# A change to a kernel

A Trainium2 kernel in raw Bass. Each change is traced through the code before it is run; then its result is given, and at the end why.

## The inputs

From the reference program:

~~~python
D_MODEL = 1024
BATCH = 1
SEQ = 256
DEPTH = 1
HEAD_DIM = 64
N_BRANCH = 4
BRANCH_WIDTH = D_MODEL // 2
SWA_HEADS = BRANCH_WIDTH // HEAD_DIM
SWA_KV_HEADS = SWA_HEADS // 4
SWA_WINDOW = 128
SWA_BLOCK = 128
CONV_CH = BRANCH_WIDTH
CONV_WIDTH = 31
FOX_HEADS = BRANCH_WIDTH // HEAD_DIM
FOX_QBLOCK = 128
FOX_FGATE_BIAS = 3.0
MOBA_HEADS = BRANCH_WIDTH // HEAD_DIM
MOBA_BLOCK = 256
MOBA_TOPK = 3
MOBA_QCHUNK = 128
D_FF = 2816
FFN_CONV_WIDTH = 3
REL_BUCKETS = 32
REL_MAX_DIST = 128
N_BIAS_HEADS = SWA_HEADS + MOBA_HEADS
EPS = 1e-6
NEG = -1e30
IN_SIZES = (
    SWA_HEADS * HEAD_DIM, SWA_KV_HEADS * HEAD_DIM, SWA_KV_HEADS * HEAD_DIM,
    2 * CONV_CH,
    FOX_HEADS * HEAD_DIM, FOX_HEADS * HEAD_DIM, FOX_HEADS * HEAD_DIM, FOX_HEADS,
    MOBA_HEADS * HEAD_DIM, MOBA_HEADS * HEAD_DIM, MOBA_HEADS * HEAD_DIM,
    N_BRANCH * D_MODEL,
)
D_IN = sum(IN_SIZES)
IN_SPLITS = tuple(int(s) for s in np.cumsum(IN_SIZES)[:-1])
CHUNK = 64
Q_BLOCK = 128
X_HEADS = 4
def setup_inputs(seed=0):
    out = dict(first_inputs(seed))
    for name, value in second_inputs(seed + 1).items():
        if name != "x":
            out[name + "_2"] = value
    return out
def setup_inputs(seed=0):
    import zlib
    import numpy as np
    out = dict(_drawn_inputs(seed))
    spreads = {}
    factors = {'sinks': 3.907,
     'lambda_k2_2': 3.256,
     'xattn_norm_g_2': 5.12,
     'mem_norm_g_2': 5.295,
     'b_gu_2': 47.185,
     'b_down_2': 54.216,
     'final_norm_g_2': 7.928,
     'ffn_norm_g_2': 6.332,
     'b_router_2': 8.0}
    for name, (base, spread) in spreads.items():
        noise = np.random.default_rng([zlib.crc32(name.encode()), seed]).standard_normal(out[name].shape)
        drawn = base * np.exp(spread * noise) if base else spread * noise
        out[name] = __import__('jax').numpy.asarray(drawn.astype(out[name].dtype))
    for name, factor in factors.items():
        out[name] = (out[name] * factor).astype(out[name].dtype)
    return out
~~~

## The kernel

This version passes the check below. Parts that the changes do not touch are left out, as marked.

~~~python
import math
from contextlib import ExitStack
import concourse.bass as bass
import numpy as np
from concourse import mybir
F32 = mybir.dt.float32
F32R = mybir.dt.float32r
I32 = mybir.dt.int32
ALU = mybir.AluOpType
ACT = mybir.ActivationFunctionType
AX = mybir.AxisListType
P = 128
S = 256
TT = S // P
D = 1024
KT = D // P
BR = D // 2
BT = BR // P
# ... lines 19 to 27 left out
EPS1, EPS2 = 1e-6, 1e-5
# ... lines 29 to 47 left out
SLOT = 2048
RING = 4
HIGHS = 3
# ... lines 51 to 63 left out
    half = ROT // 2
# ... lines 65 to 112 left out
class Done:
    def __init__(self, handle, by=1):
        self.handle, self.by, self.count, self.at = handle, by, 0, {}
    def step(self, *name):
        self.count += self.by
        if name:
            self.at[name] = self.count
        return self.handle, self.by
    def mark(self, *name):
        self.at[name] = self.count
    def last(self):
# ... lines 124 to 129 left out
    def wait_ge(self, done, value):
        if self.passed.get(done, 0) < value:
            self.passed[done] = value
            self.engine.wait_ge(done.handle, value)
class Banks:
# ... lines 135 to 138 left out
        self.idle, self.until = list(range(8)), [[] for _ in range(8)]
    def take(self, q, name, place=0):
        b = self.idle.pop(place)
        for done, step in self.until[b]:
            q.wait_ge(*done[step])
        self.of[name] = b
    def give(self, name, *until):
        b = self.of[name]
        self.until[b] = until
        self.idle.append(b)
class Split:
    def __init__(self, hi, lo):
        self.hi, self.lo = hi, lo
# ... lines 152 to 155 left out
def hybrid_moe_program(nc, a, out, const_cols):
    ctx = ExitStack()
    with ctx:
        def sem(name):
            return ctx.enter_context(nc.semaphore(name))
        pe, act, dve, pool = (Done(sem(n)) for n in ("pe_done", "act_done", "dve_done", "pool_done"))
# ... lines 162 to 173 left out
        def at(name, col, n, parts=P, dt=F32):
# ... lines 175 to 178 left out
        CONST, COLS = 0, -(-n_const // 8) * 8 + 64
        X = COLS + 4 * P
        H = X + KT * S
        HH = H + KT * S
        RSTD = HH + KT * S
# ... lines 184 to 189 left out
        const_sb = at("const_sb", CONST, n_const)
        cols_sb = at("cols_sb", COLS, 4 * P)
# ... lines 192 to 194 left out
        hs = Split(tiles(rounded("h_hi", HH, KT * S), KT), tiles(rounded("h_lo", H, KT * S), KT))
        rstd, mean_sb = at("rstd", RSTD, S), at("mean", RSTD + S, S)
# ... lines 197 to 200 left out
        banks = Banks()
        def bank(name):
            return bank_t[banks.of.get(name, 0)]
        sm_at = [SML]
        def small(name, n, parts=P, dt=F32):
            col = sm_at[0]
# ... lines 207 to 212 left out
        ident, ones = C("ident"), C("ones")
        rows = [
# ... lines 215 to 224 left out
        col_at, n_rows = {}, []
# ... lines 226 to 232 left out
        def col(name, i=0):
            return cols_sb[:, col_at[name] + i:col_at[name] + i + 1]
# ... lines 235 to 247 left out
        gain12, gain_sq = small("gain12", KT), small("gain_sq", KT)
# ... lines 249 to 256 left out
        YT = AR + 2560
        yt = tiles(at("yt", YT, 16 * S), 16)
# ... lines 259 to 268 left out
        def split_area(name, n, view):
            c = free[0]
            full = area(name, n)
# ... lines 272 to 278 left out
        KINDS = ("swa", "moba", "fox")
# ... lines 280 to 317 left out
        MIX = free[0]
        mix = tiles(area("mix", KT * S), KT)
        mix_s = Split(tiles(rounded("mix_hi", HH, KT * S), KT), tiles(rounded("mix_lo", MIX, KT * S), KT))
# ... lines 321 to 373 left out
        units, split_at = {}, {}
        def unit(name, transfers, split=True):
# ... lines 376 to 397 left out
        def memory_unit(i):
            columns(("ckv", i), w_ckv, i * 256)
        MIX_ORDER = (1, 0, 3, 2)
        for n in MIX_ORDER:
            for half in range(2):
                w_br, cs = a["w_br"][0, n], slice(half * 512, (half + 1) * 512)
# ... lines 404 to 447 left out
        high_r = [rounded(f"high{i}", HIGH0 + i * SLOT, SLOT) for i in range(HIGHS)]
        slot_of = {}
        def full_of(name):
            return slot_f[slot_of.get(name, "ring0")]
        def parts_of(name):
            return Split(high_r[split_at[name] % HIGHS], slot_r[slot_of.get(name, "ring0")])
        def landed(name):
            return slot_in[slot_of.get(name, "ring0")][("unit", name)]
# ... lines 456 to 466 left out
        YT_AT = {"swa": 0, "conv": 4, "fox": 8, "moba": 12}
# ... lines 468 to 489 left out
        def tensor_program(e):
            q = Waits(e)
            def matmul(o, lhs, rhs, start, stop):
                return e.matmul(o, lhs, rhs, start=start, stop=stop, skip_group_check=True)
# ... lines 494 to 497 left out
            def turn(name, src, ready, by):
                for i in range(4):
# ... lines 500 to 502 left out
                    for j in range(2):
                        for t in range(TT):
                            last = e.transpose(b[:, j * S + t * P:j * S + (t + 1) * P],
# ... lines 506 to 552 left out
            def memory_unit(i, between=None):
                if i < 4:
                    project(("ckv", i), ms, lambda k: pool["mem split", k], (act, ("ckv", i)), between=between)
                else:
                    project_tokens(("ckv", i), ms, lambda k: pool["mem split", k], (act, ("ckv", i)), between=between)
            q.wait_ge(*first_in["first"])
            turn("x", xin, lambda i: x_ins[i]["x"], lambda i: act if i % 2 else dve)
            def turn_rows(name, groups):
                banks.take(q, name)
                for t in groups:
                    r = n_rows[t]
                    q.wait_ge(*rows_ins[t]["rows"])
                    m = e.transpose(bank(name)[:, t * P:t * P + r], rows_sb[0:r, t * P:(t + 1) * P], ident[0:r, 0:r])
                m.then_inc(*pe.step(name))
                banks.give(name, (dve, name))
            turn_rows("cols", (0,))
            banks.take(q, "token norms")
            q.wait_ge(*dve["token norms"])
# ... lines 571 to 580 stand in the diff
                b = bank(name)
                w = Split(*(tiles(t, KT) for t in (parts_of(name).hi, parts_of(name).lo)))
                for k in range(KT):
                    q.wait_ge(*dve["lo", name, 2 * k // KT])
                    thrice(b[:, 0:S], w[:, k, 0:P], hs[:, k, :], k == 0, k == KT - 1)
                for t in range(TT):
                    for k in range(KT):
                        m = thrice(b[:, S + t * P:S + (t + 1) * P], hs[:, k, t * P:(t + 1) * P], w[:, k, P:2 * P], k == 0,
                                   k == KT - 1)
                m.then_inc(*pe.step(*name))
                banks.give(name, (dve, "ka"), (act, "va"))
            def forget_gate():
                banks.take(q, "forget")
                q.wait_ge(*dve["wfc split"])
# ... lines 595 to 603 left out
            q.wait_ge(*rest_in["rest"])
# ... lines 605 to 612 left out
            q.wait_ge(*dve["forget rows"])
# ... lines 614 to 622 left out
            def scores(n):
                for kind in KINDS:
                    banks.take(q, ("scores", kind, n))
                q.wait_ge(*act["qa", 1])
                q.wait_ge(*dve["ka"])
                q.wait_ge(*act["qd", 1])
                q.wait_ge(*dve["kd", 1])
                q.wait_ge(*act["qc", 1])
                q.wait_ge(*dve["kc", 1])
                for kind, i in ((SWA, 0), (MOBA, 0), (FOX, 0), (MOBA, 1), (SWA, 1), (FOX, 1)):
                    pair, r = n // 2, half_of(kind, n)
                    qt, kt = {SWA: (qa[r, pair, :], ka[r, :]), MOBA: (qd[r, pair, :], kd[r, pair, :]),
                              FOX: (qc[r, pair, :], kc[r, pair, :])}[kind]
                    b, c = bank(("scores", kind, n)), PARTS[i]
                    qs, ks = ((slice(128, 256), slice(0, 256)), (slice(0, 128), slice(0, 128)))[i]
                    m = matmul(b[:, c], qt[:, qs], kt[:, ks], True, True)
                    if i:
                        m.then_inc(*pe.step("scores", kind, n))
                        banks.give(("scores", kind, n), (dve, ("biased", kind, n)))
# ... lines 642 to 649 left out
            def values(n):
# ... lines 651 to 657 left out
                for kind, kb in ((SWA, 0), (MOBA, 0), (FOX, 0), (MOBA, 1), (SWA, 1), (FOX, 1)):
# ... lines 659 to 663 left out
                    if kb:
                        matmul(o[:, 128:256], v, prob[kind][:, 256:384], False, True).then_inc(*pe.step("values", kind, n))
                    else:
                        matmul(o, v, prob[kind][:, 0:256], True, False)
                for kind in KINDS:
                    if n % 2:
                        banks.give(("heads", kind, pair), (dve, ("heads", kind, pair)))
            def conv_norm(s):
                if s in (16, 17):
                    name = ("conv mean", "conv variance")[s - 16]
                    banks.take(q, name)
                    src = (conv, conv_sq)[s - 16]
                    q.wait_ge(*(dve["conv taps"], act["conv squares"])[s - 16])
                    for c in range(BT):
                        m = matmul(bank(name)[:, 0:S], ones, src[:, c, :], c == 0, c == BT - 1)
# ... lines 679 to 685 stand in the diff
                    turn_probs(("probs", kind, n), score[kind], dve["normed", kind, n])
                last = n == 7
# ... lines 688 to 693 stand in the diff
            def memory_step(i):
                if i == 0:
                    turn("mem", memx, lambda i: mem_in["mem"], lambda i: act if i % 2 else dve)
                if i == 1:
                    for j in range(4):
                        sums("mem_g", memn, j)
            step = 0
            for n in MIX_ORDER:
                for half in range(2):
                    name = ("br", n, half)
                    w = Split(*(tiles(t, BT) for t in (parts_of(name).hi, parts_of(name).lo)))
                    for jj in range(2):
                        mixed = ("mix", n, half, jj)
                        banks.take(q, mixed)
                        for j in range(2):
                            for k in range(BT):
                                q.wait_ge(*pool["branch split", n, k // 2])
# ... lines 711 to 765 left out
            for i in range(2):
                project(("upool", i), hs, h_of("attn_g"), (act, ("upool", i)))
                if i == 0:
                    banks.take(q, ("final_g", "sums"))
                    q.wait_ge(*pool["squares", "final_g"])
                    matmul(bank(("final_g", "sums"))[:, 0:S], ones, x_sq[:, 0, :], True, True).then_inc(*pe.step("sums", "final_g"))
                    banks.give(("final_g", "sums"), (act, ("root", "final_g")))
            for head in range(DIFF_H):
# ... lines 774 to 777 left out
                for c, qs, ks in ((PARTS[0], slice(128, 256), slice(0, 256)), (PARTS[1], slice(0, 128), slice(0, 128))):
                    for m in range(2):
                        name, r = ("dscores", head, m), slice(m * HD, (m + 1) * HD)
                        last = matmul(bank(name)[:, c], uq[r, head, qs], uk[r, head, ks], True, True)
                        if c is PARTS[1]:
                            last.then_inc(*pe.step(*name))
                            banks.give(name, (act, ("dexp", head, m)))
            for i in range(2):
                project_tokens(("uv", i), hs, h_of("attn_g"), (act, ("uv", i)))
            for head in range(DIFF_H):
                turn_probs(("dprobs", head), dscore[head], dve["difference", head])
            wp = full_of("wpool")[:, 0:BT * P].rearrange("p (g n) -> p g n", g=BT)
            q.wait_ge(*landed("wpool"))
            for g in range(BT):
# ... lines 792 to 798 stand in the diff
                banks.take(q, name)
                q.wait_ge(*act["uv", head // 2])
                q.wait_ge(*act["dprobs", head])
                v = [uv[:, kb, head * P:(head + 1) * P] for kb in range(2)]
                matmul(bank(name)[:, 0:S], v[0], dprob[head][:, 0:256], True, False)
                matmul(bank(name)[:, 128:256], v[1], dprob[head][:, 256:384], False, True).then_inc(*pe.step(*name))
                banks.give(name, (dve, name))
            def head_sums():
                for head in range(DIFF_H):
                    name = ("dsquares", head)
                    banks.take(q, name)
                    q.wait_ge(*act["dsquares", head])
                    matmul(bank(name)[:, 0:S], ones, rot_tmp[head], True, True).then_inc(*pe.step(*name))
                    banks.give(name, (act, ("droot", head)))
# ... lines 813 to 819 left out
            for i in (0, 1):
                half_unit(("out2", i), mix_s, mix_ready, 1).then_inc(*pe.step("out2", i))
# ... lines 822 to 1090 left out
        def sync_program(e):
            q = Waits(e)
            e.dma_start(const_sb[:, 0:2 * P], a["consts"][:, 0:2 * P]).then_inc(*first_in.step("first"))
            for i in range(4):
                cs = slice(i * 256, (i + 1) * 256)
                e.dma_start(xin[:, :, cs], a["x"][0][:, cs].rearrange("(t p) d -> p t d", p=P)).then_inc(*x_ins[i].step("x"))
            idle = [(f"ring{i}", None) for i in range(RING)]
# ... lines 1098 to 1148 left out
            for r in range(4):
                t, cs = r // 2, slice(r % 2 * 512, (r % 2 + 1) * 512)
# ... lines 1151 to 1153 left out
        def gpsimd_program(e):
# ... lines 1155 to 1201 left out
            def split_branch(n):
                for half in range(2):
                    cs = slice(BT * n + 2 * half, BT * n + 2 * half + 2)
# ... lines 1205 to 1218 left out
            for i, n in enumerate(MIX_ORDER):
                if i < 3:
                    split_branch(MIX_ORDER[i + 1])
                for half in range(2):
                    for jj in range(2):
                        d0 = half * 4 + 2 * jj
# ... lines 1225 to 1278 left out
            q.wait_ge(*pe["pools", BT - 1])
            for i in range(2):
                for c in range(2):
                    for part in range(2):
                        r0 = (2 * c + part) * NE
                        e.dma_start(bias_in[i][r0:r0 + NE, :], a["b_gu_2"][0][:, i * D + c * 512:i * D + (c + 1) * 512]).then_inc(
# ... lines 1285 to 1287 left out
            q.wait_ge(*pool["squares", "ffn_g"])
            for c in range(2):
                rs = slice((2 * c + 1) * NE, (2 * c + 2) * NE)
                for i in range(2):
                    cs = slice(i * 512, (i + 1) * 512)
# ... lines 1293 to 1295 left out
                    e.tensor_tensor(bias_r[rs, cs], bias_in[i][rs, :], bias_r[rs, cs], ALU.subtract).then_inc(*pool.step("bias lo", c))
# ... lines 1297 to 1300 left out
            for n in range(NE):
# ... lines 1302 to 1305 left out
                if n == NE // 2:
                    e.dma_start(fg_row, a["final_norm_g_2"].rearrange("(o n) -> o n", o=1).broadcast_to([P, D])).then_inc(
                        *fg_in.step("fg"))
        def scalar_program(e):
            q = Waits(e)
# ... lines 1311 to 1326 stand in the diff
                q.wait_ge(*pe[step])
                if scale is None:
                    af(dst, src, ACT.Copy).then_inc(*act.step(*name))
                else:
                    af(dst, src, ACT.Copy, scale=scale).then_inc(*act.step(*name))
            def two_of(name):
                return tiles(bank(name)[:, :], 2)
            def squares(norm, dst, src, i, ready):
                q.wait_ge(*ready)
                af(dst[:, 2 * i:2 * i + 2, :], src[:, 2 * i:2 * i + 2, :], ACT.Square, scale=D ** -0.5).then_inc(
                    *act.step("square", norm, i))
            def root(norm, eps, over):
# ... lines 1339 to 1342 left out
                af(rstd, bank((norm, "sums"))[:, 0:S], ACT.Sqrt, bias=eps_col[eps]).then_inc(*act.step("root", norm))
            def round_h(norm, blocks=range(KT)):
                for k in blocks:
                    q.wait_ge(*dve["h", norm, k])
                    af(hs.hi[:, k, :], h[:, k, :], ACT.Copy).then_inc(*act.step("h hi", norm, k))
            def memory_unit(i):
                name = ("ckv", i)
                ahead(name)
                if i < 4:
                    evac(name, ck[:, 2 * i:2 * i + 2, :], two_of(name), name)
                else:
                    evac(name, cv[:, :, (i - 4) * 256:(i - 3) * 256], two_of(name), name)
            def load_rows(t):
                r = 0
                for _, src, n in rows[t]:
                    flat = src if len(src.shape) == 1 else src.rearrange("a b -> (a b)")
                    e.dma_start(rows_sb[r:r + n, t * P:(t + 1) * P], flat.rearrange("(r p) -> r p", p=P)).then_inc(
                        *rows_ins[t].step("rows"))
# ... lines 1361 to 1363 left out
            sqrt_table()
            load_rows(3)
            load_rows(2)
            q.wait_ge(*dve["token squares"])
            q.wait_ge(*dve["eps"])
# ... lines 1369 to 1378 stand in the diff
                name = ("ub", c)
                ahead(name)
                q.wait_ge(*pe[name])
                if c >= 2:
                    q.wait_ge(*dve["glu", c - 2])
                af(th_conv[c % 2], two_of(name)[:, 1, :], ACT.Tanh, scale=0.5).then_inc(*act.step("conv tanh", c))
            for i in range(2):
                ahead(("qa", i))
                evac(("qa", i), qa[:, 2 * i:2 * i + 2, :], two_of(("qa", i)), ("qa", i), HD ** -0.5)
            q.wait_ge(*dve["forget abs"])
            af(ez, ez, ACT.Exp, scale=-1.0).then_inc(*act.step())
            q.wait_ge(*act.last())
            af(ez, ez, ACT.Ln, bias=1.0).then_inc(*act.step("forget log"))
            ahead(("ka", 0))
# ... lines 1393 to 1410 left out
            def gates(i):
# ... lines 1412 to 1415 left out
                for j in range(2):
                    af(gate[:, 2 * i + j, :], two_of(name)[:, j, :], ACT.Tanh, bias=half_b[:, 2 * i + j:2 * i + j + 1],
                       scale=0.5).then_inc(*act.step("gz", i))
# ... lines 1419 to 1429 left out
            def round_branch(n):
                for half in range(2):
                    cs = slice(BT * n + 2 * half, BT * n + 2 * half + 2)
# ... lines 1433 to 1451 left out
            def memory_step(i):
                if i == 0:
                    for j in (1, 3):
                        evac(("mem", j), memt[:, 2 * j:2 * j + 2, :], two_of(("mem", j)), ("mem", j))
                elif i == 1:
                    for j in range(4):
                        squares("mem_g", memn, memt, j, (act if j % 2 else dve)["mem", j])
                else:
                    if i == 2:
                        root("mem_g", EPS2, "ln1_g")
                        q.wait_ge(*pe["mem", 3])
                    for k in MEM_STEPS[i - 2]:
                        q.wait_ge(*dve["h", "mem_g", k])
                        af(ms.hi[:, k, :], memn[:, k, :], ACT.Copy).then_inc(*act.step("mem hi", k))
            step = 0
            for i, n in enumerate(MIX_ORDER):
# ... lines 1468 to 1470 left out
                for half in range(2):
                    ahead(("br", n, half))
                    if i == 3:
                        for jj in range(2):
                            p = 2 * half + jj
                            q.wait_ge(*dve["merged", n, half, jj])
                            af(merged_s.hi[:, 2 * p:2 * p + 2, :], merged[:, 2 * p:2 * p + 2, :], ACT.Copy).then_inc(
                                *act.step("merged hi", p))
                    if step:
                        memory_step(step - 1)
                    step += 1
            act.mark("branches end")
            memory_unit(0)
            def expert_biases():
                af(owners, C("owners").rearrange("p (c n) -> p c n", c=2), ACT.Copy).then_inc(*act.step("owners"))
                q.wait_ge(*bias_landed["bias"])
                for i in range(2):
                    af(bias_r[:, i * 512:(i + 1) * 512], bias_in[i], ACT.Copy).then_inc(*act.step("bias hi", i))
            def add_residual(w, norm):
                after_all(q, NORM_START[norm])
# ... lines 1491 to 1500 stand in the diff
            root("ln2_g", EPS1, "mem_g")
            round_h("ln2_g")
            memory_unit(1)
            after_all(q, "ff start")
            def ff_tanh(i):
# ... lines 1506 to 1508 left out
                af(th_ff[i % 2], uf[i % 3][:, 0, :], ACT.Tanh, scale=0.5).then_inc(*act.step("ff tanh", i))
            for i in range(FT):
                name = ("up", i)
                ahead(name, 2 if i else 1)
                q.wait_ge(*pe[name])
                q.wait_ge(*dve["cols"])
                if i >= 3:
                    q.wait_ge(*dve["ff", i - 3])
                for j in range(2):
                    f = j * FT + i
                    af(uf[i % 3][:, j, :], two_of(name)[:, j, :], ACT.Identity, bias=col("ffn_b", f), scale=col("tap2", f)).then_inc(
# ... lines 1520 to 1523 left out
            for i in range(FT // 2):
                ahead(("down", i))
                if i == 3:
# ... lines 1527 to 1530 left out
                    af(cosine, posf, ACT.Sin, scale=0.5).then_inc(*act.step("half sine"))
            sqrt_table()
            q.wait_ge(*dve["gain squares"])
            af(gain_sq, gain_sq, ACT.Sqrt).then_inc(*act.step("gain root"))
            q.wait_ge(*act["gain root"])
            act.mark("block2")
            after_all(q, "block2")
            for i in range(4):
                q.wait_ge(*dve["residual", "down", i])
                for k in (2 * i, 2 * i + 1):
                    af(h[:, k, :], x[:, k, :], ACT.Square, scale=gain_sq[:, k:k + 1]).then_inc(*act.step("square", "attn_g", i))
# ... lines 1542 to 1553 left out
            for i in range(2):
                ahead(("upool", i))
                evac(("upool", i), up[:, 2 * i:2 * i + 2, :], two_of(("upool", i)), ("upool", i))
                if i == 0:
                    root("final_g", EPS1, "attn_g")
# ... lines 1559 to 1564 left out
                    for i, c in enumerate(PARTS):
                        af(dmap(head, m)[:, c], b[:, c], ACT.Exp, bias=st[:, i:i + 1], accum_out=st[:, 2 + i:3 + i]).then_inc(
                            *act.step("dexp", head, m))
            for i in range(2):
                ahead(("uv", i))
# ... lines 1570 to 1585 stand in the diff
            evac(("ckv", 5), cv[:, :, 256:512], two_of(("ckv", 5)), ("ckv", 5))
            for head in range(DIFF_H):
                q.wait_ge(*dve["dheads normed", head])
                af(mix_s.hi[:, BT + head, :], mix[:, BT + head, :], ACT.Copy).then_inc(*act.step("mix hi", BT + head))
            act.mark("xattn start")
            add_residual("out2", "xattn_g")
            root("xattn_g", EPS2, "final_g")
            round_h("xattn_g")
            memory_unit(6)
            act.mark("cross start")
            after_all(q, "cross start")
            for i in range(4):
                ahead(("cq", i))
                evac(("cq", i), cq[:, 2 * i:2 * i + 2, :], two_of(("cq", i)), ("cq", i), 256 ** -0.5)
# ... lines 1600 to 1611 left out
            def round_co(head):
                q.wait_ge(*dve["cheads", head])
                af(mix_s.hi[:, 2 * head:2 * head + 2, :], co[:, 2 * head:2 * head + 2, :], ACT.Copy).then_inc(*act.step("co hi", head))
# ... lines 1615 to 1693 left out
        def vector_program(e):
            q = Waits(e)
            split_done = [0]
            def tt(o, i, j, op):
                return e.tensor_tensor(o, i, j, op)
            def ts(o, i, s1, op1, s2=None, op2=None):
                if op2 is None:
                    return e.tensor_scalar(o, i, s1, None, op1)
                return e.tensor_scalar(o, i, s1, s2, op1, op2)
            def stt(o, i, s, j, op1, op2):
                return e.scalar_tensor_tensor(out=o, in0=i, scalar=s, in1=j, op0=op1, op1=op2)
            def own():
                q.wait_ge(*dve.last())
            def rest(u, half):
                hi, full, lo = high_r[split_at[u] % HIGHS], full_of(u), parts_of(u).lo
                cs = slice(half * 1024, (half + 1) * 1024)
                q.wait_ge(*act["hi", u, half])
                tt(lo[:, cs], full[:, cs], hi[:, cs], ALU.subtract).then_inc(*dve.step("lo", u, half))
            def ahead(name, more=2):
                for u in split_order[split_done[0]:split_at[name] + more + 1]:
                    split_done[0] += 1
                    for half in range(2):
                        rest(u, half)
            def two_of(name):
                return tiles(bank(name)[:, :], 2)
            def evac(name, dst, src, step):
                q.wait_ge(*pe[step])
                e.tensor_copy(dst, src).then_inc(*dve.step(*name))
            def squares(norm, dst, src, i, ready):
# ... lines 1723 to 1725 left out
            def apply(norm, src, dst, lo=None, steps=None, gain=None):
                for k in range(KT + 2) if steps is None else steps:
                    if k == 0:
                        q.wait_ge(*act["root", norm])
                        e.reciprocal(rstd, rstd).then_inc(*dve.step("rstd", norm))
                        own()
                    if k < KT:
                        stt(dst[:, k, :], src[:, k, :], col(norm, k) if gain is None else gain[:, k:k + 1], rstd, ALU.mult, ALU.mult).then_inc(*dve.step("h", norm, k))
                    if lo is not None and k >= 2:
                        q.wait_ge(*act["h hi", norm, k - 2])
                        tt(lo[:, k - 2, :], dst[:, k - 2, :], hs.hi[:, k - 2, :], ALU.subtract).then_inc(
                            *dve.step("h split", norm, k - 2))
            def memory_unit(i):
                ahead(("ckv", i))
            e.memset(relb, 1.0).then_inc(*dve.step("relb ones"))
            for eps in eps_col:
                e.memset(eps_col[eps], eps).then_inc(*dve.step("eps"))
            for i in range(4):
# ... lines 1744 to 1748 left out
                if i == 2:
                    evac(("x", 0), x[:, 0:2, :], two_of(("x", 0)), ("x", 0))
            own()
            e.tensor_reduce(token_norm, token_sums, AX.X, ALU.add).then_inc(*dve.step("token squares"))
            evac(("x", 2), x[:, 4:6, :], two_of(("x", 2)), ("x", 2))
            q.wait_ge(*act["token roots"])
            e.reciprocal(token_norm, token_norm).then_inc(*dve.step())
            own()
            for t in range(TT):
                ts(mean_sb[:, t * P:(t + 1) * P], ident, token_norm[:, t:t + 1], ALU.mult).then_inc(*dve.step("token norms"))
            def columns_of(name, groups):
                q.wait_ge(*pe[name])
                for t in groups:
# ... lines 1762 to 1787 stand in the diff
            e.memset(glu[:, :, 0:PAD], 0.0).then_inc(*dve.step())
            for c in range(BT):
                name = ("ub", c)
                ahead(name)
# ... lines 1792 to 1797 stand in the diff
                for j in range(2 * s, min(2 * s + 2, CONV_W)):
                    for c in range(BT):
                        w = cols_sb[:, cw0 + j * BT + c:cw0 + j * BT + c + 1]
                        if j == 0:
                            own()
                            ts(conv[:, c, :], glu[:, c, 0:S], w, ALU.mult, col("conv_b", c), ALU.add).then_inc(*dve.step("tap", 0, c))
                        else:
                            q.wait_ge(*dve["tap", j - 1, c])
                            stt(conv[:, c, :], glu[:, c, j:j + S], w, conv[:, c, :], ALU.mult, ALU.add).then_inc(*dve.step("tap", j, c))
            def conv_step(s):
# ... lines 1808 to 1811 left out
                elif s == 16:
                    q.wait_ge(*pe["conv mean"])
                    ts(mean_sb, bank("conv mean")[:, 0:S], 1.0 / BR, ALU.mult).then_inc(*dve.step("conv mean"))
                    own()
                    tt(conv, conv, mean_sb.rearrange("p (o s) -> p o s", o=1).broadcast_to([P, BT, S]), ALU.subtract).then_inc(
# ... lines 1817 to 1820 left out
                elif s in (19, 20, 21, 22):
                    c = s - 19
                    if c == 0:
                        own()
                        tt(conv, conv, mean_sb.rearrange("p (o s) -> p o s", o=1).broadcast_to([P, BT, S]), ALU.mult).then_inc(
                            *dve.step())
                        own()
                    ts(conv[:, c, :], conv[:, c, :], col("conv_ln_g", c), ALU.mult, col("conv_ln_b", c), ALU.add).then_inc(
                        *dve.step("conv scaled", c))
                    q.wait_ge(*act["conv silu", c])
                    ts(conv[:, c, :], conv[:, c, :], 0.5, ALU.mult).then_inc(*dve.step())
# ... lines 1832 to 1864 left out
            def maxima(kind, n):
# ... lines 1866 to 1872 left out
                q.wait_ge(*pe["scores", kind, n])
                if n:
                    q.wait_ge(*pe["probs", kind, n - 1])
                for c, cs, t in zip(PARTS, (slice(0, 256), slice(128, 256)), (1, 0)):
# ... lines 1877 to 1879 left out
                    else:
                        tt(sc[:, c], b[:, c], toep[i % 8][:, cs], ALU.add).then_inc(*dve.step("biased", kind, n))
# ... lines 1882 to 1884 left out
                if kind == "swa":
                    own()
                    ts(nm, nm, neg_sinks[:, head_of(kind, n):head_of(kind, n) + 1], ALU.min).then_inc(*dve.step("maxima", kind, n))
            def normalise(kind, n):
                st, sc = stat_of(kind, n), score[kind]
                sm = st[:, 2:4]
                if kind == "swa":
                    q.wait_ge(*act["sink exp", n])
                    tt(sm, sm, st[:, 4:6], ALU.add).then_inc(*dve.step())
                    own()
                q.wait_ge(*act["exp", kind, n])
                e.reciprocal(sm, sm).then_inc(*dve.step())
# ... lines 1897 to 1902 stand in the diff
                normalise(KINDS[0], n)
# ... lines 1904 to 1918 stand in the diff
            dve.mark("attention end")
            after_all(q, "attention end")
            def memory_step(i):
                if i == 0:
                    for j in (0, 2):
                        evac(("mem", j), memt[:, 2 * j:2 * j + 2, :], two_of(("mem", j)), ("mem", j))
                elif i >= 2:
                    ks = MEM_STEPS[i - 2]
                    apply("mem_g", memt, memn, steps=ks)
            step = 0
# ... lines 1929 to 1934 stand in the diff
                        q.wait_ge(*pe[mixed])
                        if i == 0:
                            stt(merged[:, d0:d0 + 2, :], g, 1.0, two_of(mixed), ALU.add, ALU.mult).then_inc(*dve.step(*mixed))
                            continue
                        p = PROD[n, half, jj]
                        if i == 2 or (i == 3):
                            q.wait_ge(*(pool if i == 2 else pool)["merged", MIX_ORDER[i - 1], half, jj])
                        stt(tiles(prod[p], 2), g, 1.0, two_of(mixed), ALU.add, ALU.mult).then_inc(*dve.step(*mixed))
                        if i == 3:
# ... lines 1944 to 1953 stand in the diff
            memory_unit(0)
            def add_residual(w, norm, scale=None):
# ... lines 1956 to 1962 stand in the diff
                        own()
                    q.wait_ge(*pe[w, i])
                    if scale is None:
                        tt(xs, two_of((w, i)), xs, ALU.add).then_inc(*dve.step("residual", w, i))
                    else:
# ... lines 1968 to 1973 stand in the diff
            apply("ln2_g", x, h, hs.lo)
            memory_unit(1)
            after_all(q, "ff start")
            def ff_product(i):
                t = uf[i % 3]
                q.wait_ge(*act["ff tanh", i])
                stt(th_ff[i % 2], th_ff[i % 2], 1.0, t[:, 0, :], ALU.add, ALU.mult).then_inc(*dve.step())
                own()
                tt(ff[:, i, :], th_ff[i % 2], t[:, 1, :], ALU.mult).then_inc(*dve.step("ff", i))
            for i in range(FT):
                name, t = ("up", i), uf[i % 3]
                ahead(name)
                q.wait_ge(*act["ff first", i])
                for lag, tap in ((1, "tap1"), (2, "tap0")):
                    if lag == 2:
                        own()
                    for j in range(2):
                        f = j * FT + i
                        stt(t[:, j, lag:S], two_of(name)[:, j, 0:S - lag], col(tap, f), t[:, j, lag:S], ALU.mult, ALU.add).then_inc(
# ... lines 1993 to 1996 left out
            for i in range(FT // 2):
                ahead(("down", i))
                if i == 1:
                    q.wait_ge(*lams_in["lams"])
                    for n in range(2):
                        own()
                        tt(lprod, lams[:, 2 * n * HD:(2 * n + 1) * HD], lams[:, (2 * n + 1) * HD:(2 * n + 2) * HD], ALU.mult).then_inc(
# ... lines 2004 to 2073 left out
            def difference(head):
# ... lines 2075 to 2081 left out
                ts(s1, s1, lamv[:, 2:3], ALU.mult).then_inc(*dve.step())
                own()
                for i, c in enumerate(PARTS):
                    ts(e1[:, c], e1[:, c], s1[:, i:i + 1], ALU.mult).then_inc(*dve.step())
                for i, c in enumerate(PARTS):
                    if i == 0:
                        own()
                    stt(e0[:, c], e0[:, c], s0[:, i:i + 1], e1[:, c], ALU.mult, ALU.subtract).then_inc(*dve.step("difference", head))
            dmaxima(0)
            for head in range(DIFF_H):
                if head + 1 < DIFF_H:
                    dmaxima(head + 1)
# ... lines 2094 to 2108 stand in the diff
                tt(mix_s.lo[:, k, :], mix[:, k, :], mix_s.hi[:, k, :], ALU.subtract).then_inc(*dve.step("mix split", k))
            for head in range(DIFF_H):
                q.wait_ge(*act["droot", head])
                e.reciprocal(rot_tmp[head], rot_tmp[head]).then_inc(*dve.step())
                own()
                stt(mix[:, BT + head, :], mix[:, BT + head, :], col("subln"), rot_tmp[head], ALU.mult, ALU.mult).then_inc(
# ... lines 2115 to 2120 left out
            apply("xattn_g", x, h, hs.lo)
# ... lines 2122 to 2126 left out
            def cross_softmax(head):
# ... lines 2128 to 2134 left out
                for t in range(TT):
                    ts(ex[:, t * S:(t + 1) * S], ex[:, t * S:(t + 1) * S], st[:, 2 + t:3 + t], ALU.mult).then_inc(
                        *dve.step("cnormed", head))
            def split_co(head):
# ... lines 2139 to 2141 left out
                tt(mix_s.lo[:, 2 * head:2 * head + 2, :], co[:, 2 * head:2 * head + 2, :], mix_s.hi[:, 2 * head:2 * head + 2, :],
                   ALU.subtract).then_inc(*dve.step("co split", head))
# ... lines 2144 to 2326 left out
            last = x_tok[:, 1, 512:D]
# ... lines 2328 to 2338 left out
            for r in range(4):
                t, cs = r // 2, slice(r % 2 * 512, (r % 2 + 1) * 512)
# ... lines 2341 to 2352 left out
        def _(e):
            sync_program(e)
        @block.gpsimd
        def _(e):
            gpsimd_program(e)
        @block.scalar
        def _(e):
            scalar_program(e)
        @block.tensor
        def _(e):
            tensor_program(e)
        @block.vector
        def _(e):
# ... lines 2366 to 2386 left out
~~~

## The check

Each version is built for the chip and then run in the instruction-level simulator with its race detector on. The run must end, and the outputs must be finite and agree with the reference within bounds. A version can fail by a data race, a semaphore race, a deadlock, NaN or inf, wrong values, a read of memory that it has not written, or a refusal by the build. The simulator fills memory that was never written with NaN and refuses most reads of bytes that still belong to an earlier tile. The race detector takes semaphore waits and drains, with what follows from them, as order. Queue order serves between TensorE's matmuls and transposes, except in the row-tile case below; on another engine it does not order a compute instruction's write after an earlier compute instruction's read, whatever the distance. It also counts as data races, when nothing orders them, two engines on one PSUM bank and 32-partition quadrant, reads included; two matmuls from different row tiles of one tiling mode into one bank and quadrant; and two Pool instructions in which different Q7 cores both read or both write the same 16 partitions, the cores being counted from each operand's start partition. A wait on an engine's compute instruction covers its earlier compute instructions. Most reads of SBUF or PSUM bytes last written under another tensor's name are refused, padding included.

## Change 1, to the kernel above

~~~diff
--- before.py
+++ after.py
@@ -571,10 +571,17 @@
             for t in range(TT):
                 m = matmul(bank("token norms")[:, t * P:(t + 1) * P], ones, mean_sb[:, t * P:(t + 1) * P], True, True)
             m.then_inc(*pe.step("token norms"))
-            banks.give("token norms", (dve, "token rows"))
+            banks.give("token norms", (act, "token rows"))
+            banks.take(q, "idle products")
+            for _ in range(2):
+                m = matmul(bank("idle products")[:, 0:S], ones, const_sb[:, 0:S], True, True)
+            m.then_inc(*pe.step("idle products"))
+            banks.give("idle products", (pe, "idle products"))
             for c in range(BT):
                 project(("ub", c), hs, h_of("ln1_g"), (dve, ("glu", c)),
-                        between=None if c else lambda: turn_rows("more cols", (1, 2, 3)))
+                        between=None if c else lambda: turn_rows("more cols", (2, 3)))
+                if c == 1:
+                    turn_rows("last cols", (1,))
             def ka_and_va():
                 name = ("ka", 0)
                 banks.take(q, name)
@@ -679,7 +686,8 @@
                     m.then_inc(*pe.step(name))
                     banks.give(name, ((dve, "conv mean"), (act, "conv root"))[s - 16])
             for n in range(8):
-                scores(n)
+                if n == 0:
+                    scores(n)
                 project(("gz", 2 * n), hs, h_of("ln1_g"), (act, ("gz", 2 * n)))
                 conv_norm(13 + 3 * n)
                 for kind in KINDS:
@@ -688,6 +696,7 @@
                 project(("gz", 2 * n + 1), hs, h_of("ln1_g"), (act, ("gz", 2 * n + 1)), between=(lambda: values(n)) if last else None)
                 conv_norm(14 + 3 * n)
                 if not last:
+                    scores(n + 1)
                     values(n)
                 conv_norm(15 + 3 * n)
             pe.mark("attention end")
@@ -792,7 +801,7 @@
                 banks.take(q, ("pools", g))
                 q.wait_ge(*pool["pooled", g])
                 matmul(bank(("pools", g))[:, 0:S], wp[:, g, :], pooled[:, g, :], True, True).then_inc(*pe.step("pools", g))
-                banks.give(("pools", g), (dve, ("pools", g)))
+                banks.give(("pools", g), (dve, ("mix split", g)))
             pe.mark("wpool")
             for head in range(DIFF_H):
                 name = ("dheads", head)
@@ -1311,16 +1320,17 @@
             split_done = [0]
             def af(o, i, f, **k):
                 return e.activation(o, i, f, **k)
+            def high(u, half):
+                hi, full, cs = high_r[split_at[u] % HIGHS], full_of(u), slice(half * 1024, (half + 1) * 1024)
+                af(hi[:, cs], full[:, cs], ACT.Copy).then_inc(*act.step("hi", u, half))
             def ahead(name, more=2):
                 for u in split_order[split_done[0]:split_at[name] + more + 1]:
                     split_done[0] += 1
-                    hi, full = high_r[split_at[u] % HIGHS], full_of(u)
                     q.wait_ge(*landed(u))
                     if split_at[u] >= HIGHS:
                         q.wait_ge(*pe[split_order[split_at[u] - HIGHS]])
                     for half in range(2):
-                        cs = slice(half * 1024, (half + 1) * 1024)
-                        af(hi[:, cs], full[:, cs], ACT.Copy).then_inc(*act.step("hi", u, half))
+                        high(u, half)
             def sqrt_table():
                 af(spare[0:1, 0:1], ones[0:1, 0:1], ACT.Sqrt).then_inc(*act.step())
             def evac(name, dst, src, step, scale=None):
@@ -1369,10 +1379,14 @@
             af(token_norm, token_norm, ACT.Sqrt, bias=eps_col[EPS1]).then_inc(*act.step("token roots"))
             for i in (1, 3):
                 evac(("x", i), x[:, 2 * i:2 * i + 2, :], two_of(("x", i)), ("x", i))
+            split_done[0] = 1
+            q.wait_ge(*landed(("ub", 0)))
+            high(("ub", 0), 0)
+            evac(("token rows",), rstd, bank("token norms")[:, 0:S], ("token norms",))
+            round_h("ln1_g", range(0, KT // 2))
+            high(("ub", 0), 1)
+            round_h("ln1_g", range(KT // 2, KT))
             load_rows(1)
-            round_h("ln1_g", range(0, KT // 2))
-            ahead(("ub", 0), 0)
-            round_h("ln1_g", range(KT // 2, KT))
             q.wait_ge(*wfc_in["wfc"])
             af(wfc_s.hi, wfc, ACT.Copy).then_inc(*act.step("wfc hi"))
             for c in range(BT):
@@ -1491,10 +1505,13 @@
                 for i in range(4):
                     if i == 1 and norm == "ffn_g":
                         expert_biases()
-                    ahead((w, i))
+                    if i == 2:
+                        sqrt_table()
+                    if i < 3:
+                        ahead((w, i))
                     if i % 2:
                         squares(norm, h, x, i, dve["residual", w, i])
-                sqrt_table()
+                ahead((w, 3))
             act.mark("ln2 start")
             add_residual("out", "ln2_g")
             act.mark("ff start")
@@ -1570,16 +1587,15 @@
                 evac(("uv", i), uv[:, :, i * 256:(i + 1) * 256], two_of(("uv", i)), ("uv", i))
             for head in range(DIFF_H):
                 evac(("dprobs", head), dprob[head], bank(("dprobs", head))[:, 0:384], ("dprobs", head))
+            q.wait_ge(*pe["pools", BT - 1])
+            for g in range(BT):
+                af(mix_s.hi[:, g, :], bank(("pools", g))[:, 0:S], ACT.Copy, scale=col("pool_scale", g)).then_inc(
+                    *act.step("mix hi", g))
             ahead(("ckv", 5))
             sqrt_table()
             for head in range(DIFF_H):
                 q.wait_ge(*dve["dheads", head])
                 af(rot_tmp[head], mix[:, BT + head, :], ACT.Square, scale=DIFF_V ** -0.5).then_inc(*act.step("dsquares", head))
-            for g in range(BT):
-                q.wait_ge(*dve["pools", g])
-                if g == 0:
-                    q.wait_ge(*pe["pools", 3])
-                af(mix_s.hi[:, g, :], mix[:, g, :], ACT.Copy).then_inc(*act.step("mix hi", g))
             for head in range(DIFF_H):
                 q.wait_ge(*pe["dsquares", head])
                 af(rot_tmp[head], bank(("dsquares", head))[:, 0:S], ACT.Sqrt, bias=eps_col[EPS2]).then_inc(*act.step("droot", head))
@@ -1762,26 +1778,24 @@
                     r = n_rows[t]
                     e.tensor_copy(cols_sb[:, t * P:t * P + r], bank(name)[:, t * P:t * P + r]).then_inc(*dve.step(name))
             columns_of("cols", (0,))
-            evac(("token rows",), rstd, bank("token norms")[:, 0:S], ("token norms",))
-            own()
             split_done[0] = 1
-            for half in range(2):
-                for k in range(4 * half, 4 * half + 4):
-                    q.wait_ge(*(act if k // 2 % 2 else dve)["x", k // 2])
-                    stt(h[:, k, :], x[:, k, :], col("ln1_g", k), rstd, ALU.mult, ALU.mult).then_inc(*dve.step("h", "ln1_g", k))
-                for k in range(4 * half, 4 * half + 4):
-                    q.wait_ge(*act["h hi", "ln1_g", k])
-                    tt(hs.lo[:, k, :], h[:, k, :], hs.hi[:, k, :], ALU.subtract).then_inc(*dve.step("h split", "ln1_g", k))
-                rest(("ub", 0), half)
-            columns_of("more cols", (1, 2, 3))
+            rest(("ub", 0), 0)
+            q.wait_ge(*act["token rows"])
+            def low_first(k):
+                q.wait_ge(*act["h hi", "ln1_g", k])
+                tt(hs.lo[:, k, :], h[:, k, :], hs.hi[:, k, :], ALU.subtract).then_inc(*dve.step("h split", "ln1_g", k))
+            for k in range(KT):
+                q.wait_ge(*(act if k // 2 % 2 else dve)["x", k // 2])
+                stt(h[:, k, :], x[:, k, :], col("ln1_g", k), rstd, ALU.mult, ALU.mult).then_inc(*dve.step("h", "ln1_g", k))
+                if k:
+                    low_first(k - 1)
+                if k == KT // 2:
+                    rest(("ub", 0), 1)
+            low_first(KT - 1)
+            columns_of("more cols", (2, 3))
             own()
             ts(col("subln"), col("subln"), 1.0 - LAM_INIT, ALU.mult).then_inc(*dve.step())
             ts(cols_sb[:, cw0:cw0 + CONV_W * BT], cols_sb[:, cw0:cw0 + CONV_W * BT], 0.5, ALU.mult).then_inc(*dve.step("cols scaled"))
-            g1, g2 = (cols_sb[:, col_at[n]:col_at[n] + KT] for n in ("final_g", "attn_g"))
-            tt(gain12, g1, g2, ALU.mult).then_inc(*dve.step())
-            tt(gain_sq, g1, g1, ALU.mult).then_inc(*dve.step())
-            own()
-            ts(gain_sq, gain_sq, EPS2, ALU.add, 1.0 / D, ALU.mult).then_inc(*dve.step("gain squares"))
             q.wait_ge(*sinks_in["sinks"])
             ts(neg_sinks, sinks, -1.0, ALU.mult).then_inc(*dve.step())
             ts(half_b, cols_sb[:, col_at["b_gate"]:col_at["b_gate"] + 32], 0.5, ALU.mult).then_inc(*dve.step("half bias"))
@@ -1792,6 +1806,13 @@
                 q.wait_ge(*act["conv tanh", c])
                 stt(glu[:, c, PAD:PAD + S], th_conv[c % 2], 1.0, two_of(name)[:, 0, :], ALU.add, ALU.mult).then_inc(
                     *dve.step("glu", c))
+            columns_of("last cols", (1,))
+            own()
+            g1, g2 = (cols_sb[:, col_at[n]:col_at[n] + KT] for n in ("final_g", "attn_g"))
+            tt(gain12, g1, g2, ALU.mult).then_inc(*dve.step())
+            tt(gain_sq, g1, g1, ALU.mult).then_inc(*dve.step())
+            own()
+            ts(gain_sq, gain_sq, EPS2, ALU.add, 1.0 / D, ALU.mult).then_inc(*dve.step("gain squares"))
             q.wait_ge(*act["wfc hi"])
             tt(wfc_s.lo, wfc, wfc_s.hi, ALU.subtract).then_inc(*dve.step("wfc split"))
             def taps(s):
@@ -1897,6 +1918,11 @@
                 own()
                 for i, c in enumerate(PARTS):
                     ts(sc[:, c], sc[:, c], sm[:, i:i + 1], ALU.mult).then_inc(*dve.step("normed", kind, n))
+            def heads(n):
+                for kind in KINDS:
+                    q.wait_ge(*pe["values", kind, n])
+                    e.tensor_copy(yt[:, YT_AT[kind] + n // 2, :], bank(("heads", kind, n // 2))[:, 0:S]).then_inc(
+                        *dve.step("heads", kind, n // 2))
             for n in range(8):
                 maxima(KINDS[0], n)
                 maxima(KINDS[1], n)
@@ -1904,15 +1930,14 @@
                 maxima(KINDS[2], n)
                 normalise(KINDS[1], n)
                 normalise(KINDS[2], n)
+                if n % 2 == 0 and n:
+                    heads(n - 1)
                 ahead(("gz", 2 * n))
                 conv_step(13 + 3 * n)
                 ahead(("gz", 2 * n + 1))
                 conv_step(14 + 3 * n)
-                if n % 2:
-                    for kind in KINDS:
-                        q.wait_ge(*pe["values", kind, n])
-                        e.tensor_copy(yt[:, YT_AT[kind] + n // 2, :], bank(("heads", kind, n // 2))[:, 0:S]).then_inc(
-                            *dve.step("heads", kind, n // 2))
+                if n == 7:
+                    heads(n)
                 conv_step(15 + 3 * n)
             for n in range(4):
                 dve.mark("branch", n)
@@ -1929,6 +1954,8 @@
             for i, n in enumerate(MIX_ORDER):
                 for half in range(2):
                     ahead(("br", n, half))
+                    if step >= 3:
+                        memory_step(step - 1)
                     for jj in range(2):
                         mixed, d0 = ("mix", n, half, jj), half * 4 + 2 * jj
                         g = gate[:, n * KT + d0:n * KT + d0 + 2, :]
@@ -1944,10 +1971,13 @@
                             own()
                             tt(merged[:, d0:d0 + 2, :], merged[:, d0:d0 + 2, :], tiles(prod[p], 2), ALU.add).then_inc(
                                 *dve.step("merged", n, half, jj))
+                    if i == 3:
+                        for jj in range(2):
+                            d0 = half * 4 + 2 * jj
                             q.wait_ge(*act["merged hi", d0 // 2])
                             tt(merged_s.lo[:, d0:d0 + 2, :], merged[:, d0:d0 + 2, :], merged_s.hi[:, d0:d0 + 2, :],
                                ALU.subtract).then_inc(*dve.step("merged split", d0 // 2))
-                    if step:
+                    if step in (1, 2):
                         memory_step(step - 1)
                     step += 1
             dve.mark("branches end")
@@ -1956,7 +1986,8 @@
                 after_all(q, NORM_START[norm])
                 for i in range(4):
                     xs = x[:, 2 * i:2 * i + 2, :]
-                    ahead((w, i))
+                    if i < 2:
+                        ahead((w, i))
                     if norm == "xattn_g":
                         q.wait_ge(*act["square", "final_g", 3])
                         apply("final_g", x, x, steps=(2 * i, 2 * i + 1))
@@ -1968,6 +1999,8 @@
                         stt(xs, two_of((w, i)), scale, xs, ALU.mult, ALU.add).then_inc(*dve.step("residual", w, i))
                     if i % 2 == 0:
                         squares(norm, h, x, i, dve["residual", w, i])
+                    if i >= 2:
+                        ahead((w, i))
             dve.mark("ln2 start")
             add_residual("out", "ln2_g", 0.5)
             dve.mark("ff start")
@@ -2094,15 +2127,14 @@
                 difference(head)
             for i in range(2):
                 ahead(("uv", i))
-            memory_unit(5)
             for g in range(BT):
                 q.wait_ge(*pe["pools", g])
-                ts(mix[:, g, :], bank(("pools", g))[:, 0:S], col("pool_scale", g), ALU.mult).then_inc(*dve.step("pools", g))
+                q.wait_ge(*act["mix hi", g])
+                stt(mix_s.lo[:, g, :], bank(("pools", g))[:, 0:S], col("pool_scale", g), mix_s.hi[:, g, :], ALU.mult,
+                    ALU.subtract).then_inc(*dve.step("mix split", g))
             for head in range(DIFF_H):
                 evac(("dheads", head), mix[:, BT + head, :], bank(("dheads", head))[:, 0:S], ("dheads", head))
-            for g in range(BT):
-                q.wait_ge(*act["mix hi", g])
-                tt(mix_s.lo[:, g, :], mix[:, g, :], mix_s.hi[:, g, :], ALU.subtract).then_inc(*dve.step("mix split", g))
+            memory_unit(5)
             def low_head(head):
                 k = BT + head
                 q.wait_ge(*act["mix hi", k])
~~~

### Trace

1. The hunks, in the diff's order.
 - Tensor queue: the "token norms" bank is released by `(act, "token rows")`. A bank "idle products" is added. Row group 1 moves from "more cols" to "last cols", after ub 1.
 - `scores(n)` for n>0 moves to before `values(n-1)`.
 - Pools banks are released by `(dve, ("mix split", g))`.
 - Scalar queue: `high()` is factored out. The start writes `rstd` from PSUM and issues `load_rows(1)` later.
 - `add_residual` on ACT: `sqrt_table` moves to i == 2, and the last `ahead` moves after the squares.
 - The pools rounding on ACT reads PSUM with a `pool_scale` scale.
 - Vector queue: the start becomes a pipelined k loop. The gain products move. `heads` is deferred to the next even n.
 - Vector queue: `memory_step` and the merged split move. `ahead` in `add_residual` moves. Pools go straight to `mix_s.lo`, and `memory_unit(5)` moves last.

2. Idle products. `const_sb[:, 0:S]` is 256 columns, and the first DMA fills `const_sb[:, 0:2 * P]`, also 256. The queue waits on `first_in["first"]` before the turn of x. Both matmuls start and stop alone, and nobody reads the result. The next taker waits on a PE count already issued. Nothing is wrong here.

3. Token rows on ACT. `evac(("token rows",), rstd, bank("token norms")[:, 0:S], ...)` waits `pe[("token norms",)]`. DVE then does `q.wait_ge(*act["token rows"])` before reading `rstd`. The bank release names the same ACT step. `mean_sb` was read by PE; later DVE writes to it are ordered through ACT's wait. ACT's read of a PSUM bank is legal, and "cols" sits in another bank.

4. Can the start loop lock?
 - ACT: high 0, token rows, round h 0 to 3, high 1, round h 4 to 7.
 - DVE: `rest(("ub", 0), 0)` needs high 0. Then h0, then h1 with low 0 (needs h hi 0).
 - Middle, k=4: h4, low 3 (needs h hi 3, available since h3 was issued), then `rest(("ub", 0), 1)` needs high 1, which ACT reaches after h hi 3.
 - k=5: low 4 needs h hi 4, and h4 is already done. Last: low 7 after h7.
 No cycle. Both sides set `split_done[0] = 1`, so unit 0 is split exactly once.

5. Row groups. "more cols" now carries groups 2 and 3, "last cols" group 1. Reads between the two copies on DVE are subln, conv_w and b_gate. `final_g` and `attn_g` are read after `columns_of("last cols", (1,))` and `own()`. The `rows` list and the place of `rows_sb` are left out, so which columns lie in group 1 cannot be read. The moved gain lines fit group 1 holding at least one of those two. PE waits `rows_ins[1]["rows"]`; ACT issues that load after the h rounding, which depends on nothing after ub 0. No printed line shows a fault.

6. Scores ahead of values: do the banks lock? Start with idle 0..7.
 - n=0: scores take 0,1,2; gz0 takes 3; probs take 4,5,6; gz1 takes 7. scores(1) takes the three score banks again, waiting on biased(0), long done by DVE. If `values` pops the front, heads take 3,4,5.
 - n=1: gz2 takes 6, conv mean 7, probs the three score banks (biased 1), gz3 6, variance 7. scores(2) waits for the probs evacuations of n=1. values(1) gives 3,4,5 until DVE heads 0.
 - n=2: gz4 takes 6, probs 7 and two others, gz5 the third; scores(3) takes 3,4,5 and needs `heads(1)`, which DVE runs at n=2 after normalise, before `ahead(("gz", 4))`.
 `heads(1)` needs values(1), already ahead of scores(3) on PE. The same shape holds at n=4 and 6. At n=7 no scores follow, and `heads(7)` keeps its place.

7. Score buffers. `maxima` waits `pe["probs", kind, n - 1]` before overwriting `score`, so early scores only fill PSUM. `normalise` has waited on the exps before the statistics are reused.

8. Branch loop. Steps 1 and 2 keep memory_step 0 and 1 at the end; steps 3 to 7 run 2 to 6 first. At step 3 DVE waits `act["root", "mem_g"]`; ACT runs it in its step 3, from sums whose squares were queued at step 2. At i=3 ACT waits for both merged pieces before its memory step, but `apply` with `lo` None does not wait on ACT's mem hi, so no cycle forms.

9. The removed wait between jj=0 and jj=1 at i=3: does it expose `prod`? Formerly ACT's merged hi separated the `tt` read of `prod[p]` from the next `stt` write. PROD's definition is left out. However, i=1 writes four products with no wait on Pool, since that wait is only for `i == 2 or (i == 3)`; so the four within a branch must be distinct, at least there. The next `own()` covers the sum, and `merged hi` is awaited per `d0 // 2`. It does not fail on the printed lines.

10. Residuals. DVE now calls `ahead((w, i))` first only for i<2. `ahead((w, 1))` reaches index +2, which is (w,3), so the products of 2 and 3 have their low parts. After residual 2 DVE waits for high w+4, produced by ACT at i=2, before ACT's `squares` 3. After residual 3, ACT's final `ahead((w, 3))` follows squares 3, which needs only residual 3. No cycle. ACT's Square after the Sqrt load is safe: the back end places a load wherever one is needed, by the Trainium skill's ScalarE page.

11. Pools. `mix_s.hi` lies at HH, over `hs.hi`. ACT waits `pe["pools", BT - 1]`, which on PE follows the uv projections, the last readers of `hs`. DVE waits `act["mix hi", g]`, then reads the same bank: ACT and DVE are ordered per bank, and the four pools banks differ. The Trainium skill's PSUM page allows a VectorE instruction one PSUM tensor input; here it is one, with `mix_s.hi` from SBUF. The scale is a [P,1] operand, which the ScalarE page allows for ACTIVATE. The values match, hi being the rounded product and lo the remainder. `mix[:, g]` for g<4 has no printed reader left.

12. `memory_unit(5)` after the dheads copies: PE's printed dheads loop precedes `head_sums`, and dheads needs only ACT's uv and dprobs. ACT's `ahead(("ckv", 5))` waits for units at least three back, no later than uv. The lines that place ckv 5 on PE (813 to 819) are left out.

13. Weighing: no cycle, race or unwritten read appears on printed lines. Remaining doubts are the hidden row groups, PROD, and Copy with a pointer scale. The riskiest new access is ACT's early write of `mix_s.hi` over `hs.hi`, closed by `q.wait_ge(*pe["pools", BT - 1])`. The version is expected to pass.

Verdict before the run: it passes the check (chance of passing: 81 in 100).

### Result

The version failed with a data race.

~~~text
RaceCondition: Single-core race (core 0)
READ(cols_sb_50) without proper synchronization with prior op WRITE(cols_sb_50) which is DVE instruction #19, but this READ is only synchronized with DVE instructions through #18.
Prior Instruction I-15206 : DVE TensorCopy wait:S[pe_done]>=5 out=[dt.float32@cols_sb_50_set:[[512, 128], [1, 112]]] in=[dt.float32@bank4_set:[[512, 128], [1, 112]]]  update:S[dve_done]++1
Current Instruction I-15210 : DVE TensorScalarPtr wait:S[act_done]>=6 out=[dt.float32@h_sb_52_set:[[2048, 128], [1, 256]]] in=[dt.float32@x_sb_51_set:[[2048, 128], [1, 256]], dt.float32@cols_sb_50_set:[[512, 128], [1, 1]], dt.float32@rstd_55_set:[[256, 128], [1, 256]]] op0=AluOpType.mult reverse0=False op1=AluOpType.mult reverse1=False apply_transpose=False is_tensor_scalar_addr=False is_scalar_tensor_tensor=True is_tensor_tensor_scan=False negate_second_output=False  update:S[dve_done]++1
~~~

## Trying a fix

The message names a read of `cols_sb` by the current `TensorScalarPtr`, ordered only behind DVE instructions through #18. The unordered write is #19, the `TensorCopy` of `columns_of("cols", (0,))`. The reader is the first `stt` of the k loop, which takes `col("ln1_g", k)`. Formerly the DVE copy of the token rows and an `own()` stood between them, and that `own()` covered #19 too. The change moved the copy to ACT and deleted the `own()`. Its replacement, `act["token rows"]`, orders `rstd` but follows no wait on #19; `rest` waits on ACT as well. A DVE wait on its own count must return before the loop. One `own()` after the token rows wait covers every k. The later column copies, for "more cols" and "last cols", already have theirs.

~~~diff
--- before.py
+++ after.py
@@ -1782,4 +1782,5 @@
             rest(("ub", 0), 0)
             q.wait_ge(*act["token rows"])
+            own()
             def low_first(k):
                 q.wait_ge(*act["h hi", "ln1_g", k])
~~~

The restored `own()` waits for DVE's last issued step, which is the first half of the low parts and so lies after #19; every `ln1_g` read is then ordered. That step needs only ACT's first `high`, so no cycle arises, and no count or space changes. The race stopped the run near its start, so later parts of the change are still unproven: the score banks, the merged loop and the pools rounding. Those weigh most. Chance of passing: 80 in 100.

The patched version passed the check.

The pass confirms that `own()` closes the race; that the score, merged and pools hunks are each sound alone is not proven, and the patched version was not run on a chip. The `own()` also waits for the first half of the low parts, where a wait on the copy would do. "must return before the loop" is too strong: ACT could have waited for the copy before the token rows.

## Why change 1 failed

The deciding rule is the check's: DVE queue order is not order. The Trainium skill's Vector engine page agrees that a same-engine read after write needs a semaphore. That page also measured one intervening DVE op as removing stale reads, and `rest` intervenes here, so harm on a chip is doubtful.

The trace in hindsight. Step 4 ran the new loop by hand but asked only whether it could lock. Step 3 followed `q.wait_ge(*act["token rows"])` only for `rstd` and `mean_sb`, and step 5 listed reads of other columns after the later copies. Step 1 did not record the deleted `own()`.

The printed diff showed it: the `-` lines hold `own()` just before the old loop, and no `+` line before the new one waits on the copy. Tracing the ACT wait back through PE reaches `dve["token norms"]`, whose writes come before `columns_of("cols", (0,))`.

Step 13's "no cycle, race or unwritten read appears on printed lines" was therefore false. Step 6 starts from an assumed idle list of 0..7, which the printed lines do not fix, so its bank numbers are an example; the race does not turn on them.

To carry over. When a change drops a wait on the Vector engine's own count, for instance because a step moves to another engine, list every earlier Vector access that this wait covered. Check that each later access that conflicts with one is still ordered behind it, by a drain or by a wait, direct or through another engine, that reaches the count of the earlier access and not just of an instruction before it.
